# A change to a kernel

A Trainium2 kernel in Tile. Each change is traced through the code before it is run; then its result is given, and at the end why.

## The inputs

From the reference program:

~~~python
D_MODEL = 1024
BATCH = 1
SEQ = 512
DEPTH = 2
GRID_W = 64
CTX_LEN = 256
HEAD_DIM = 64
ROPE_BASE = 10000.0
EPS = 1e-6
NEG_INF = -1e30
ATTN_SCALE = HEAD_DIM ** -0.5
Q_BLOCK = 128
CHUNK = 128
A_GROUPS = 4
A_GROUP_DIM = 128
A_WIDTH = A_GROUPS * A_GROUP_DIM
B_HEADS = 4
B_QK_WIDTH = 2 * B_HEADS * HEAD_DIM
B_V_DIM = 2 * HEAD_DIM
B_V_WIDTH = B_HEADS * B_V_DIM
KV_START = 2 * A_WIDTH + B_QK_WIDTH
EVEN_IN = 2 * A_WIDTH + 2 * B_QK_WIDTH + B_V_WIDTH
EVEN_OUT = A_WIDTH + B_V_WIDTH
C_HEADS = 16
C_KV_HEADS = 4
C_GROUP = C_HEADS // C_KV_HEADS
WINDOW = 128
C_Q_WIDTH = C_HEADS * HEAD_DIM
C_KV_WIDTH = C_KV_HEADS * HEAD_DIM
C_IN = C_Q_WIDTH + 2 * C_KV_WIDTH
FFN_HIDDEN = ((8 * D_MODEL + 3 * 256 - 1) // (3 * 256)) * 256
N_EVEN = (DEPTH + 1) // 2
N_ODD = DEPTH // 2
N_MIXERS = 2
EXPAND = 2
D_INNER = EXPAND * D_MODEL
HG_HEAD_DIM = 128
HG_HEADS = D_INNER // HG_HEAD_DIM
HG_CHUNK = 32
N_HG_LAYERS = (DEPTH + 1) // 2
MLA_NOPE_DIM = 128
MLA_ROPE_DIM = 64
def setup_inputs(seed=0):
    out = dict(first_inputs(seed))
    for name, value in second_inputs(seed + 1).items():
        if name != "x":
            out[name + "_2"] = value
    return out
def setup_inputs(seed=0):
    import zlib
    import numpy as np
    out = dict(_drawn_inputs(seed))
    spreads = {}
    factors = {'norm1_g': 8.0,
     'norm2_g': 6.494,
     'sgu_b': 3.498,
     'diff_lq1': 200.0,
     'diff_lk1': 4.092,
     'diff_lq2': 4.177,
     'diff_subln_g': 8.0,
     'odd_sink': 8.0,
     'final_g': 2.7,
     'mla_qa_norm_2': 3.384,
     'ada_b_2': 3.043}
    for name, (base, spread) in spreads.items():
        noise = np.random.default_rng([zlib.crc32(name.encode()), seed]).standard_normal(out[name].shape)
        drawn = base * np.exp(spread * noise) if base else spread * noise
        out[name] = __import__('jax').numpy.asarray(drawn.astype(out[name].dtype))
    for name, factor in factors.items():
        out[name] = (out[name] * factor).astype(out[name].dtype)
    return out
~~~

## The kernel

This version passes the check below. Parts that the changes do not touch are left out, as marked.

~~~python
import math
from collections import deque
from contextlib import ExitStack
import numpy as np
import concourse.bass as bass
import concourse.tile as tile
from concourse import mybir
from concourse._compat import with_exitstack
F32 = mybir.dt.float32
F32R = mybir.dt.float32r
I32 = mybir.dt.int32
AF = mybir.ActivationFunctionType
# ... lines 13 to 15 left out
TL, TC = 512, 256
T = TL + TC
# ... lines 18 to 26 left out
SMALL = {}
# ... lines 28 to 49 left out
class Kern:
# ... lines 51 to 73 left out
    def nm(self, s):
        self.n += 1
        return f"{s}_{self.n}"
# ... lines 77 to 88 left out
    def ps(self, shape, tag="pj", key=None):
        b = self.banks.popleft()
        self.own.setdefault((key or self.cur, tag), deque()).append(b)
        return self.pp.tile(shape, F32, tag=f"b{b}", bufs=1, name=self.nm(tag))
# ... lines 93 to 100 left out
    def run(self, streams, filler=None, limit=3):
        pending, active = deque(streams), []
        fill = [filler, 0.0, None] if filler is not None else None
        while pending or active:
            self.background()
            while pending and len(active) < limit:
                active.append([pending.popleft(), self.t, None])
# ... lines 108 to 142 left out
    def side(self, gen):
        self.sides.append([gen, 0.0, None, 0.0])
# ... lines 145 to 161 left out
    def take(self, tag, n):
        while self.live.get(tag, 0) + n > self.cap[tag]:
            yield lambda: self.live.get(tag, 0) + n <= self.cap[tag]
        self.live[tag] = self.live.get(tag, 0) + n
    def give(self, tag, n, key=None):
        self.live[tag] -= n
        own = self.own.get((key or self.cur, tag))
        for _ in range(min(n, len(own or ()))):
            self.banks.append(own.popleft())
# ... lines 171 to 197 left out
    def mm(self, out, lhsT, rhs, start, stop):
        n = 1
        for x in rhs.shape[1:]:
            n *= x
        m = lhsT.shape[1]
        c = 4 * n / 2.4
        if rhs.dtype == F32R:
            c = n / 2.4 if n >= 256 else c
        elif m <= 32:
            c = c / 4 + 24
        elif m <= 64:
            c = max(c / 2, 80)
        else:
            c = max(c, 218)
        self.t += c
        self.nc.tensor.matmul(out, lhsT=lhsT, rhs=rhs, start=start, stop=stop, skip_group_check=True)
# ... lines 214 to 227 left out
    def _ahead(self, nraw, nsp):
        while self.wq and len(self.wraw) < nraw:
# ... lines 230 to 233 left out
            self.wraw.append((src, v))
        while self.wraw and len(self.wsp) < nsp:
# ... lines 236 to 241 left out
            self.wsp.append((src, hi, lo))
# ... lines 243 to 253 left out
    def proj(self, srcs, acts, evac, cols=BOTH):
        KT = sum(x.shape[1] for x in srcs)
        yield from self.take("pj", len(cols))
        ps = [self.ps([128, c1 - c0]) for c0, c1 in cols]
        k = 0
        for src in srcs:
            hi, lo = self.weight(src)
            for kk in range(src.shape[1]):
                yield from self.until(lambda: acts[k] is not None)
                ah, al = acts[k]
                for i, (w, a) in enumerate(((hi, ah), (hi, al), (lo, ah))):
                    for p, (c0, c1) in zip(ps, cols):
                        self.mm(p, w[:, kk], self.av(a, c0, c1), k == 0 and i == 0, k == KT - 1 and i == 2)
# ... lines 267 to 271 left out
        self.give("pj", len(cols))
    def first(self, srcs, nm, evacs, gis=None):
# ... lines 274 to 278 left out
        yield from self.take("pj", n)
        ps = [{b: self.ps([128, size[b]]) for b in base} for _ in srcs]
# ... lines 281 to 283 left out
        for j, (gi, (c0, c1)) in enumerate(zip(gis, gs)):
            b = 0 if c1 <= TL else TL
            last = not any((0 if e <= TL else TL) == b for _, e in gs[j + 1:])
            for part in range(2):
                for k in range(KD):
                    yield from self.until(lambda: (nm.lo if part else nm.hi)[gi] > k)
                    a = self.av(nm.acts[k][part], c0, c1)
                    for m, (hi, lo) in enumerate(ws):
                        out = ps[m][b][:, c0 - b:c1 - b]
                        self.mm(out, hi[:, k], a, (m, b) not in begun, last and part == 1 and k == KD - 1)
                        begun.add((m, b))
                        if not part:
                            self.mm(out, lo[:, k], a, False, False)
# ... lines 297 to 299 left out
        self.give("pj", n)
    def proj_tok(self, srcs, acts, evac):
        ws = [self.weight(srcs[0])]
        self._ahead(3, 1)
        ws.append(self.weight(srcs[1]))
        for t in range(6):
            yield from self.take("pj", 1)
            pt = self.ps([128, 256])
            c = t * 128
            for k in range(8):
                ah, al = acts[k]
                hi, lo = ws[k // 4]
                for i, (a, w) in enumerate(((ah, hi), (ah, lo), (al, hi))):
                    self.mm(pt, self.av(a, c, c + 128), w[:, k % 4], k == 0 and i == 0, k == 7 and i == 2)
# ... lines 314 to 318 left out
            self.give("pj", 1)
    def square(self, acc, x, n, scale=1.0, last=False):
# ... lines 321 to 324 left out
        acc.append(sq)
# ... lines 326 to 330 left out
    def colsum(self, accs, n):
        nt = n // 128
        pcol = self.ps([128, len(accs), nt], "sc")
        for a, sqs in enumerate(accs):
            for i, sq in enumerate(sqs):
                for j in range(nt):
                    for b in range(4):
                        self.mm(pcol[32 * b:32 * b + 32, a, j:j + 1], sq[:, j * 128 + 32 * b:j * 128 + 32 * b + 32], self.ones[:, 0:1],
# ... lines 339 to 342 left out
    def spread(self, r):
        nt = r.shape[1]
        pb = self.ps([128, nt * 128], "sc")
        for j in range(nt):
            self.mm(pb[:, j * 128:(j + 1) * 128], r[:, j:j + 1].to_broadcast([128, 128]), self.ident, j == 0, True)
        return pb
    def rms(self, tiles, cols, dim):
# ... lines 350 to 354 left out
        yield from self.take("sc", 1)
# ... lines 356 to 359 left out
        self.give("sc", 1)
        yield from self.take("sc", 1)
        return self.spread(r)
    def norm(self, h, groups, l, gname, sc, sh, avail=None, gate=None, alloc=None, pre=None):
# ... lines 364 to 374 left out
        def group(gi):
# ... lines 376 to 390 left out
            yield from self.take("sc", 1)
# ... lines 392 to 395 left out
            if two:
                rs.append(self.rtile(n // 128))
# ... lines 398 to 403 left out
            self.give("sc", 1)
# ... lines 405 to 408 left out
            if nm.acts is None:
                nm.acts = alloc() if alloc is not None else [tuple(t[:, i * T:i * T + T] for i in range(2)) for t in (self.ac(dt=F32R) for _ in range(KD))]
            yield from self.take("sc", len(rs) + 2)
            rb = [self.spread(r) for r in rs]
            gv = box["gp"][:, :, 0] if two else g[:, :, v]
            tp = [self.ps([128, n], "sc") for _ in range(2)]
# ... lines 415 to 435 left out
            self.give("sc", len(rs) + 2)
# ... lines 437 to 446 left out
    def ada(self, first, pace):
# ... lines 448 to 452 left out
        def load():
            u = todo.popleft()
            if u < burst and u % 4 < 3:
                raw = [self.ac([128, 4, 256], name="wa")[:, :, :] for _ in range(2)]
# ... lines 457 to 461 left out
            raws.append(raw)
        for _ in range(4 if burst else 1):
            load()
        yield 3000
        for u in range(first, last):
# ... lines 467 to 470 left out
            yield from self.take("sc", 1)
            pa = self.ps([128, 256], "sc")
            for k in range(8):
                j = k % 4
                self.mm(pa[32 * j:32 * j + 32, :], cv[:, k, :], raw[k // 4][:, j, :], k < 4, k >= 4)
# ... lines 476 to 480 left out
            self.give("sc", 1)
            yield from self.take("sc", 1)
            pt = self.ps([128, 2, 128], "sc")
# ... lines 484 to 487 left out
            bo, _ = SMALL[f"ada_b{l}"]
# ... lines 489 to 492 left out
            self.give("sc", 1)
# ... lines 494 to 525 left out
    def lead_order(out, groups):
# ... lines 527 to 529 left out
        for _ in range(groups - 1):
# ... lines 531 to 533 left out
    def out_lead(self, w, acts, evac, groups, count):
        g = groups[0]
        yield from self.take("pj", 4)
        ps = [self.ps([128, g[1] - g[0]]) for _ in range(4)]
        for u in range(2):
            for m in range(4):
                hi, lo = self.weight(w[m][u])
                for kk in range(8):
# ... lines 542 to 544 left out
                    for i, (wt, a) in enumerate(((hi, ah), (hi, al), (lo, ah))):
                        self.mm(ps[m], wt[:, kk], self.av(a, *g), k == 0 and i == 0, k == 15 and i == 2)
# ... lines 547 to 549 left out
                if u:
                    evac(m, g)(ps[m])
                    count[0] = m + 1
                    self.give("pj", 1)
# ... lines 554 to 574 left out
    def ffn(self, ws, nm, h, gate, cols, groups, count):
        nc = self.nc
        win, wout, _ = ws
# ... lines 578 to 610 left out
    def softmax_exp(self, parts, scale):
# ... lines 612 to 614 left out
        for i, (p, _) in enumerate(parts):
# ... lines 616 to 621 left out
        yield sum(p.shape[1] for p, _ in parts) * 1.04 + 300
        sums = self.tiny(n, "sums")
        for i, (p, o) in enumerate(parts):
            nc.scalar.activation(o, p, AF.Exp, bias=nm, scale=scale, accum_out=sums[:, i:i + 1])
        yield sum(p.shape[1] for p, _ in parts) * 0.85 + 600
# ... lines 627 to 640 left out
    def even_mixer(self, ws, nm, evac, groups, count):
        nc = self.nc
        tok, fm, wout, _ = ws
        self.sguw = self.table("sguw", [128, 4, 128])
        lam = self.const([128, 1], "lam")
        pr = self.wide(64, "pr")
        e = self.tiny(2, "le")
        for i, (q, k) in enumerate((("lq1", "lk1"), ("lq2", "lk2"))):
            nc.vector.tensor_tensor(out=pr, in0=self.sm(q), in1=self.sm(k), op=ALU.mult)
            nc.vector.tensor_reduce(out=e[:, i:i + 1], in_=pr, axis=AX.X, op=ALU.add)
# ... lines 651 to 653 left out
        vt = [self.t6([128, 6, 256], name="v") for _ in range(2)]
# ... lines 655 to 659 left out
        def ev_u(pl, pc):
# ... lines 661 to 663 left out
            u.append(t)
# ... lines 665 to 687 left out
        def ev_qk(dst):
            def ev(pl, pc):
# ... lines 690 to 692 left out
                dst.append(d)
# ... lines 694 to 698 left out
        def chunk_mlp(g):
            yield from self.take("pj", 2)
            pmL, pmC = self.ps([128, 4, 128]), self.ps([128, 2, 128])
            for n in range(6):
                pm = pmL[:, n] if n < 4 else pmC[:, n - 4]
                self.mm(pm, vt[g // 2][:, n, (g % 2) * 128:(g % 2) * 128 + 128], self.sguw[:, g], n in (0, 4), True)
            o, _ = SMALL["sgub"]
# ... lines 706 to 711 left out
            self.give("pj", 2)
# ... lines 713 to 718 left out
        def ev_vv(t, pt):
            if t == 0:
                vv.append(self.t6([128, 6, 256], name="vv"))
# ... lines 722 to 724 left out
        buf = [self.ac() for _ in range(4)]
# ... lines 726 to 732 left out
        def unit(p, qb):
            lat = qb < 4
            qs = slice(qb * 128, qb * 128 + 128)
# ... lines 736 to 742 left out
            for i in range(2):
# ... lines 744 to 746 left out
                yield from self.take("sc", 1 + lat)
                if lat:
                    pl = self.ps([128, TL], "sc")
                    self.mm(pl, q[p][r0:r0 + 64, qs], k[p][r0:r0 + 64, :TL], True, True)
                    parts.append((pl, pt[:, :TL]))
                pc = self.ps([128, TC], "sc")
                self.mm(pc, q[p][r0:r0 + 64, qs], k[p][r0:r0 + 64, TL:T], True, True)
                parts.append((pc, pt[:, TL:T]))
                yield 100
                r_.append((yield from self.softmax_exp(parts, ATTN_SCALE)))
                self.give("sc", 1 + lat)
                pt_.append(pt)
# ... lines 759 to 768 left out
            yield from self.take("pj", 1 + lat)
# ... lines 770 to 780 left out
            self.give("pj", 1 + lat)
            yield from self.take("pj", 1)
            po = self.ps([128, 128])
            for n in range(n0, 6):
                self.mm(po, aT[:, n], vv[p // 2][:, n, (p % 2) * 128:(p % 2) * 128 + 128], n == n0, n == 5)
            yield 100
            on, ss, _ = st[p]
            aTs.append(aT)
# ... lines 789 to 791 left out
            self.give("pj", 1)
            st[p][2] += 1
        def finish(p):
            yield lambda: st.get(p, [0, 0, 0])[2] == 6
            on, ss, _ = st[p]
            rs = self.tiny(6, "ors")
            self.rsqrt(rs, ss, 1.0 / 128)
            yield 1500
            nc.vector.tensor_tensor(out=on, in0=on, in1=rs.unsqueeze(2).to_broadcast([128, 6, 128]), op=ALU.mult)
            yield 900
            for c0, w in ((0, 4), (4, 2)):
                yield from self.take("pj", 1)
                pT = self.ps([128, w, 128])
                for n in range(w):
                    self.tr(pT[:, n], on[:, c0 + n])
                nc.vector.tensor_scalar(out=yt[p][:, c0 * 128:(c0 + w) * 128].rearrange("p (n c) -> p n c", c=128), in0=pT, scalar1=gsub, scalar2=None, op0=ALU.mult)
                yield 700
                self.give("pj", 1)
            st[p][2] = 7
        def splits():
            for g in range(4):
                yield from self.until(lambda: begun[0] == 24 and free[0] > 0)
                free[0] -= 1
                t = self.ac(dt=F32R).rearrange("p (a b) -> p a b", b=T)
                y[g] = self.split(u[g], None, t[:, 0], t[:, 1])
                yield 1000
            for p in range(4):
                yield from self.until(lambda: st[p][2] == 7 and st[3][2] >= 6)
                t = self.t6([128, 2, T], F32R, "y")
                y[4 + p] = self.split(yt[p], None, t[:, 0], t[:, 1])
                yield 1000
        streams = []
        for p in range(4):
            for qb in range(6):
                streams.append(unit(p, qb))
                if p and qb == 2:
                    streams.append(finish(p - 1))
        streams += [finish(3), splits()]
        self.run(streams, self.out_proj(lambda k: [wout[k]], y, evac, groups, count), limit=4)
    def odd_order(self):
        A = self.A
        fm = [A["odd_fm"][m] for m in range(10)]
        tok = [A["odd_tok"][0, i] for i in range(2)]
        out = [A["odd_out"][m] for m in range(KD)]
        return tok, fm, out, fm[8:] + tok + fm[:8] + out + out
    def odd_mixer(self, ws, nm, evac, groups, count):
        nc = self.nc
        tok, fm, wout, _ = ws
        self.wmask = self.table("wmask", [128, 2, 128])
        k, q = [], []
        def temps():
            t = self.tg("yy", [128, 2, TL])
            return t[:, 0], t[:, 1]
        def ev_k(pl, pc):
            k.append(self.t3([128, T], name="k"))
            x, xs = temps()
            nc.scalar.copy(x, pl)
            nc.scalar.copy(k[-1][:, TL:], pc)
            self.rope(k[-1][:, :TL], x, xs)
        def ev_q(pl):
            x, xs = temps()
            nc.scalar.copy(x, pl)
            q.append(self.tg("q", [128, TL]))
            self.rope(q[-1], x, xs)
        v = [self.t3([128, 3, 256], name="v") for _ in range(2)]
        def ev_v(t, pt):
            nc.scalar.copy(v[t // 3][:, t % 3], pt)
        self.drain(self.first(fm[8:], nm, [ev_k, ev_k]))
        acts = nm.acts
        self.drain(self.proj_tok(tok, acts, ev_v))
        for m in range(8):
            self.drain(self.proj([fm[m]], acts, ev_q, (LAT,)))
        so, _ = SMALL["sink"]
        yy = [self.tg("yy", [128, 2, TL], F32R) for _ in range(8)]
        yh = [(t[:, 0], t[:, 1]) for t in yy]
        free = deque(self.ac()[:, :1280].rearrange("p (i n c) -> p i n c", i=2, c=128) for _ in range(8))
        done = [0, 0]
        self.cap = {"sc": OD[0], "pj": OD[1]}
        def unit(pr, b, j):
            t0 = max(b - 1, 0)
            mid = 0 < b < 3
            c = 4 * pr + j
# ... lines 874 to 892 stand in the diff
                e = sA[i][:, 3 if b == 0 else 2]
                nc.vector.tensor_tensor(out=e, in0=e, in1=self.wmask[:, 1 if b == 0 else 0], op=ALU.add)
                nc.vector.tensor_reduce(out=mx[:, i, 0:1], in_=sA[i].rearrange("p a b -> p (a b)"), axis=AX.X, op=ALU.max)
            m = mx[:, :, 0]
            if mid:
                for i in range(2):
                    nc.vector.tensor_tensor(out=sB[i], in0=sB[i], in1=self.wmask[:, 1], op=ALU.add)
                    nc.vector.tensor_reduce(out=mx[:, i, 1:2], in_=sB[i], axis=AX.X, op=ALU.max)
                m2 = self.tiny(2, "m2")
                nc.vector.tensor_tensor(out=m2, in0=m, in1=mx[:, :, 1], op=ALU.max)
                m = m2
            nm = self.tiny(2, "nm")
            nc.vector.scalar_tensor_tensor(out=nm, in0=m, scalar=ATTN_SCALE, in1=sink, op0=ALU.mult, op1=ALU.max)
            nc.vector.tensor_scalar(out=nm, in0=nm, scalar1=-1.0, scalar2=None, op0=ALU.mult)
            sums = self.tiny(6, "sums").rearrange("p (a b) -> p a b", b=3)
            ds = self.tiny(2, "ds")
            nc.vector.tensor_tensor(out=ds, in0=nm, in1=sink, op=ALU.add)
            yield 2600 if mid else 2000
            yield from self.until(lambda: len(free) > 1)
            P = free.popleft()
            PT = free.popleft()
            P, Pb, PT, PTb = [P[:, 0], P[:, 1]], P, [PT[:, 0], PT[:, 1]], PT
            for i in range(2):
                nc.scalar.activation(P[i][:, 0:4], sA[i], AF.Exp, bias=nm[:, i:i + 1], scale=ATTN_SCALE, accum_out=sums[:, i, 0:1])
                if mid:
# ... lines 918 to 924 stand in the diff
            else:
                nc.vector.tensor_tensor(out=tot, in0=sums[:, :, 0], in1=sums[:, :, 2], op=ALU.add)
            r = self.tiny(2, "r")
            nc.vector.reciprocal(r, tot)
            for i in range(2):
                yield from self.take("pj", 1)
                pT = self.ps([128, 4, 128])
                for n in range(4):
                    self.tr(pT[:, n], P[i][:, n])
                (nc.vector.tensor_copy if i else nc.scalar.copy)(PT[i][:, 0:4], pT)
                yield 800
                self.give("pj", 1)
            if mid:
                yield from self.take("pj", 1)
                pT = self.ps([128, 2, 128])
                for i in range(2):
                    self.tr(pT[:, i], P[i][:, 4])
                (nc.vector.tensor_copy if j % 2 else nc.scalar.copy)(PTb[:, :, 4], pT)
                yield 600
                self.give("pj", 1)
            free.append(Pb)
            yield from self.take("pj", 1)
            pr_ = self.ps([128, 2, 128])
            po, rb = pr_[:, 0], pr_[:, 1]
            for i in range(2):
                self.mm(rb[64 * i:64 * i + 64], r[:, i:i + 1].to_broadcast([128, 64]), self.ident, True, True)
            for n, t in enumerate(keys):
                for i in range(2):
                    self.mm(po[64 * i:64 * i + 64], v[t // 3][:, t % 3, (2 * pr + i) * 64:(2 * pr + i) * 64 + 64], PT[i][:, n], False, n == nk - 1)
            yield 100
            bs = slice(b * 128, b * 128 + 128)
            free.append(PTb)
            rs = self.sq128()
            nc.scalar.copy(rs, rb)
            o = self.sq128()
            nc.vector.tensor_tensor(out=o, in0=po, in1=rs, op=ALU.mult)
            self.split(o, None, yh[c][0][:, bs], yh[c][1][:, bs])
            yield 500
            self.give("pj", 1)
            done[b // 2] += 1
        def out():
            yield from self.until(lambda: done[0] == 16)
            yield from self.out_proj(lambda k: [wout[k]], yh, evac, groups[:1], count)
        self.run([unit(pr, b, j) for b0 in (0, 2) for pr in range(2) for b in (b0, b0 + 1) for j in range(4)], out(), limit=OD[2])
        self.cap = {"pj": 4, "sc": 4}
        for kk in range(KD):
            self.drain(self.proj([wout[kk]], yh, evac(kk, groups[1]), (groups[1],)))
            count[1] = kk + 1
    def hg_order(self):
        A = self.A
        fm = [[A["hg_fm"][h, i] for i in range(4)] for h in range(16)]
        tok = [[A["hg_tok"][p, i] for i in range(2)] for p in range(8)]
        out = [[A["hg_out"][m][:, 0:8], A["hg_out"][m][:, 8:16]] for m in range(KD)]
        order = []
        for h in range(16):
            order += [fm[h][0], fm[h][1], fm[h][2]]
            if h % 2 == 0:
                order += tok[h // 2]
            order.append(fm[h][3])
        return tok, fm, out, order + self.lead_order(out, 2)
    def hgrn(self, ws, nm, out):
        nc, A = self.nc, self.A
        tok, fm, _, _ = ws
        self.hgm = self.table("hgm", [128, 6, 32])
        lg = self.sm("lb")
        ex = self.const([128, 32], "lbx")
        nc.vector.tensor_tensor(out=ex, in0=lg, in1=lg, op=ALU.subtract)
        nc.scalar.activation(ex, ex, AF.Exp)
        rc = self.const([128, 32], "lbr")
        nc.vector.reciprocal(rc, ex)
        nc.vector.tensor_tensor(out=ex, in0=ex, in1=rc, op=ALU.mult)
        lb = self.const([128, 32], "lbv")
        nc.vector.tensor_tensor(out=lb, in0=ex, in1=ex, op=ALU.subtract)
        om = self.const([128, 32], "lbo")
        nc.vector.tensor_scalar(out=om, in0=lb, scalar1=-1.0, scalar2=1.0, op0=ALU.mult, op1=ALU.add)
        dram = [self.dp.tile([128, T], F32, tag=f"hga{h}", name=f"hga{h}") for h in range(16)]
        last = {}
        hd = [dict() for _ in range(16)]
        vp = {}
        stage = {"proj": -1, "free": -1}
# ... lines 1005 to 1012 left out
        def ev_f(h, d):
            def ev(pl, pc):
# ... lines 1015 to 1020 left out
                for sl, p in ((slice(0, TL), pl), (slice(TL, T), pc)):
# ... lines 1022 to 1026 left out
        def ev_v(p):
            def ev(t, pt):
                if t == 0:
                    vp[p] = [self.t3([128, 3, 256], name="hv") for _ in range(2)]
# ... lines 1031 to 1063 left out
        def build():
            yield from self.until(lambda: "z" in stage)
            for h in range(16):
# ... lines 1067 to 1080 left out
                else:
                    t = [self.t3([128, T], F32R, "sp") for _ in range(2)]
# ... lines 1083 to 1088 left out
    def hgrn_head(self, e, vm):
# ... lines 1090 to 1098 left out
        def diag(x, y, out):
            for n in range(6):
                for j in range(4):
                    t0 = n * 128 + 32 * j
                    self.mm(out(n, j), x[:, t0:t0 + 32], y(t0), n in (0, 4) if out is dS else n == 0, True)
# ... lines 1104 to 1109 left out
        yield from self.take("sc", 1)
        p0 = self.ps([128, 6, 32], "sc")
        diag(ks, lambda t0: q[:, t0:t0 + 32], lambda n, j: p0[32 * j:32 * j + 32, n])
        P = Pt
        pd, pS = p0, None
        for li, c in enumerate((1, 2, 4, 8, 16, 32, 64)):
# ... lines 1116 to 1119 left out
            yv = lambda t0: self.apv(QP, t0, [[2 * c, 16 // c], [T + c, 2], [1, c]])
# ... lines 1121 to 1127 left out
            if c < 16:
# ... lines 1129 to 1134 left out
                self.give("sc", 1)
                yield from self.take("sc", 1)
                pd = self.ps([128, 6, 32], "sc")
                diag(xc, yv, lambda n, j: pd[32 * j:32 * j + 32, n])
            elif c == 16:
                sel(li, pd)
                yield 300
                self.give("sc", 1)
                yield from self.take("sc", 2)
                pS = [self.ps([128, 4, 128], "sc"), self.ps([128, 2, 128], "sc")]
                diag(xc, lambda t0: self.apv(QP, t0, [[2 * c, 1], [T + c, 2], [1, c]]), dS)
            else:
                for n in range(6):
                    for j in range(128 // c):
                        s0, t0 = n * 128 + c * j, n * 128 + c * (j ^ 1)
                        self.mm(pS[n // 4][c * j:c * j + c, n % 4, c * (j ^ 1):c * (j ^ 1) + c],
                                e["KR"][:, j % 2, s0:s0 + c], e["QP"][:, 1 - j % 2, t0:t0 + c], False, True)
# ... lines 1152 to 1162 left out
        self.give("sc", 2)
        for j in range(4):
            rows = slice(32 * j, 32 * j + 32)
            msk = self.hgm[rows, 5].bitcast(I32).unsqueeze(1).to_broadcast([32, 6, 32])
            nc.vector.copy_predicated(sT[rows, :, 32 * j:32 * j + 32], msk, dg[rows])
        orders = ((4, 5, 0, 1, 2, 3), (5, 4, 3, 2, 1, 0))
        S = {}
        for d in range(2):
# ... lines 1171 to 1173 left out
            for i0 in (0, 3):
                ns = od[i0:i0 + 3][:5 - i0]
                yield from self.take("sc", 1)
                pk = self.ps([128, 3, 128], "sc")
# ... lines 1178 to 1182 left out
                self.give("sc", 1)
                yield from self.take("sc", 1)
                pu = self.ps([128, 3, 128], "sc")
                for i, n in enumerate(ns):
                    self.mm(pu[:, i], kt[:, i], vm[n], i == 0, True)
# ... lines 1188 to 1196 left out
                self.give("sc", 1)
        yield from self.take("sc", 2)
        po = [self.ps([128, 4, 128], "sc"), self.ps([128, 2, 128], "sc")]
        for n in range(6):
            out = po[n // 4][:, n % 4]
            ops = [(sT[:, n], vm[n])]
            for d in range(2):
                if (d, n) in S:
                    ops.append((e["QP"][:, 1 - d, n * 128:n * 128 + 128], S[d, n]))
            for i, (l, r) in enumerate(ops):
                self.mm(out, l, r, n in (0, 4) and i == 0, i == len(ops) - 1)
            yield 0
        on = self.t3([128, 6, 128], name="hon")
# ... lines 1210 to 1213 left out
        self.give("sc", 2)
# ... lines 1215 to 1223 left out
        for c0, w in ((0, 4), (4, 2)):
            yield from self.take("sc", 1)
            pT = self.ps([128, w * 128], "sc")
            for n in range(w):
                self.tr(pT[:, n * 128:n * 128 + 128], on[:, c0 + n])
            sl = slice(c0 * 128, (c0 + w) * 128)
            nc.vector.scalar_tensor_tensor(out=a[:, sl], in0=pT, scalar=self.sm("ognorm"), in1=e["z"][:, sl], op0=ALU.mult, op1=ALU.mult)
            yield 700
            self.give("sc", 1)
# ... lines 1233 to 1240 left out
    def mla_acts(self):
        ts = [self.ac(dt=F32R) for _ in range(8)]
# ... lines 1243 to 1248 left out
    def mla(self, ws, nm, out):
        nc, A = self.nc, self.A
        wkv, wqa, wz, _, _ = ws
# ... lines 1252 to 1262 left out
        def ev_qa(pl):
            qa.append(self.t2([128, TL], name="qa"))
# ... lines 1265 to 1279 left out
        def projections():
# ... lines 1281 to 1283 left out
            PTs.extend(self.t6([128, 6, 256], F32R, "PT") for _ in range(2))
# ... lines 1285 to 1289 left out
        def knorm():
            yield from self.until(lambda: "kv" in box)
            kn = self.t3([128, T], name="kn")
            for c0, c1 in BOTH:
# ... lines 1294 to 1296 left out
                self.give("sc", 1)
# ... lines 1298 to 1300 left out
            for c0, w in ((0, 4), (4, 2)):
                yield from self.take("pj", 1)
# ... lines 1303 to 1307 left out
                self.give("pj", 1)
# ... lines 1309 to 1315 left out
        def qnorm():
            rb = yield from self.rms(qa, LAT, 256)
            qn = []
            for i in range(2):
                o, _ = SMALL["qan"]
                nc.vector.scalar_tensor_tensor(out=qa[i], in0=qa[i], scalar=self.small[:, o + i:o + i + 1], in1=rb, op0=ALU.mult, op1=ALU.mult)
                qn.append(self.split2(qa[i]))
            yield 1500
            self.give("sc", 1)
# ... lines 1325 to 1327 left out
        def pair(pr):
            yield from self.until(lambda: used[0] >= 2 * pr - 2 and (pr == 0 or pr - 1 in pairs))
            wi = self.tg("wi", [128, 1280])
            nc.sync.dma_start(out=wi, in_=A["mla_i"][pr])
            yield 3500
            M = []
            for i in range(2):
                yield from self.take("pj", 1)
                pm = self.ps([128, 2, 128])
                for kt in range(2):
                    c = 256 + i * 256 + kt * 128
                    self.mm(pm[:, kt], wi[:, c:c + 128], wi[:, i * 128:i * 128 + 128], kt == 0, True)
                Mt = self.t2([128, 2, 2, 128], F32R, "M")
                yield 100
                M.append(self.split(pm, None, Mt[:, 0], Mt[:, 1]))
                yield 800
                self.give("pj", 1)
# ... lines 1345 to 1348 left out
            yield from self.take("pj", 1)
            pq = self.ps([128, TL])
            for kt in range(2):
                w = slice(256 + kt * 128, 384 + kt * 128)
                for i, (a, b) in enumerate(((wvh, qn[kt][0]), (wvh, qn[kt][1]), (wvl, qn[kt][0]))):
                    self.mm(pq, a[:, w], b, kt == 0 and i == 0, kt == 1 and i == 2)
# ... lines 1355 to 1358 left out
            self.give("pj", 1)
            self.rope(x, x, self.t2([128, TL], name="xs"))
            yield 4000
            q2 = [self.t2([128, TL], F32R, "q2") for _ in range(2)]
            for i in range(2):
                rows, other = slice(64 * i, 64 * i + 64), slice(64 - 64 * i, 128 - 64 * i)
                nc.scalar.copy(q2[i][rows], x[rows])
                nc.vector.tensor_tensor(out=q2[i][other], in0=x[rows], in1=q2[i][rows].bitcast(F32), op=ALU.subtract)
            pairs[pr] = (M, wvh, wvl, q2)
        def prep(h):
            pr, i = h // 2, h % 2
            yield from self.until(lambda: pr in pairs and used[0] >= h - 1)
            mh, ml = pairs[pr][0][i]
            qn = box["qn"]
            yield from self.take("pj", 1)
            pa = self.ps([128, TL])
            for kt in range(2):
                for j, (w, x) in enumerate(((mh, qn[kt][0]), (mh, qn[kt][1]), (ml, qn[kt][0]))):
                    self.mm(pa, w[:, kt], x, kt == 0 and j == 0, kt == 1 and j == 2)
# ... lines 1378 to 1380 left out
            self.give("pj", 1)
            heads[h] = qa_
        free = [4]
        def unit(h, qb):
            pr, i = h // 2, h % 2
# ... lines 1386 to 1389 left out
            q2 = pairs[pr][3]
            rows = slice(64 * i, 64 * i + 64)
            qs = slice(qb * 128, qb * 128 + 128)
            yield from self.take("sc", 2)
            sl, sc = self.ps([128, TL], "sc"), self.ps([128, TC], "sc")
            for s, ks in ((sl, slice(0, TL)), (sc, slice(TL, T))):
                self.mm(s, qah[:, qs], knh[:, ks], True, False)
                self.mm(s, qah[:, qs], knl[:, ks], False, False)
                self.mm(s, qal[:, qs], knh[:, ks], False, False)
                self.mm(s, q2[i][:, qs], kp2[:, ks], False, False)
                self.mm(s, q2[i][rows, qs], kpl[rows, ks], False, True)
# ... lines 1401 to 1406 left out
            self.give("sc", 2)
# ... lines 1408 to 1419 left out
            cs = slice(qb % 2 * 128, qb % 2 * 128 + 128)
            for g in range(2):
                yield from self.take("pj", 1)
# ... lines 1423 to 1430 left out
                self.give("pj", 1)
            cnt[key] = cnt.get(key, 0) + 1
        def av(h, hf):
            pr, i = h // 2, h % 2
# ... lines 1435 to 1438 left out
            _, wvh, wvl, _ = pairs[pr]
            yield from self.take("pj", 1)
            po = self.ps([128, 256])
            for n in range(6):
                for j, (w, x) in enumerate(((kth, PTh), (kth, PTl), (ktl, PTh))):
                    self.mm(po, w[:, n], x[:, n], n == 0 and j == 0, n == 5 and j == 2)
# ... lines 1445 to 1449 left out
            self.give("pj", 1)
            yield from self.until(lambda: h in zt and (h | 1) in zt)
            yield from self.take("pj", 1)
            pv = self.ps([128, 256])
            w = slice(i * 128, i * 128 + 128)
            for j, (a, x) in enumerate(((wvh, oh), (wvh, ol), (wvl, oh))):
                self.mm(pv, a[:, w], x, j == 0, j == 2)
            yield 100
            z = zt[h][:, hf * 256:hf * 256 + 256]
            nc.vector.tensor_tensor(out=z, in0=pv, in1=z, op=ALU.mult)
            yield 500
            self.give("pj", 1)
            if hf == 1:
                if h < 14:
                    nc.sync.dma_start(out=dram[h], in_=zt[h])
                used[0] = h + 1
        self.drain(self.first(wqa, nm, [ev_qa, ev_qa], [0]))
        streams = [qnorm(), pair(0), knorm(), prep(0)]
        for h in range(16):
            if h % 2 == 0 and h < 14:
                streams.append(pair(h // 2 + 1))
            if h < 15:
                streams.append(prep(h + 1))
            streams += [unit(h, 0), unit(h, 1), av(h, 0), unit(h, 2), unit(h, 3), av(h, 1)]
        res = [None] * 16
        def build():
            yield from self.until(lambda: "z" in box)
            for h in range(16):
                if h >= 8:
                    yield from self.until(lambda: used[0] >= 16)
                if h >= 14:
                    a = zt[h]
                else:
                    a = self.t2([128, TL], name="ma")
                    nc.sync.dma_start(out=a, in_=dram[h])
                    yield 2000 if h in (0, 8) else 0
                if h < 8:
                    t = self.ac(dt=F32R)
                    res[h] = self.split(a, None, t[:, :TL], t[:, TL:2 * TL])
                else:
                    res[h] = self.split2(a)
                yield 800
        self.side(build())
        self.run(streams, projections(), limit=LIM)
    def post(self, y, groups, l, gname, xsrc, avail, count, store=None):
        nc = self.nc
        box = {}
        def group(gi):
            c0, c1 = groups[gi]
            n = c1 - c0
            v = 0 if c1 <= TL else 1
            acc = []
            for k in range(KD):
                yield from self.until(lambda: avail(gi, k))
                yield 700 if k < KD - 1 else 300
                self.square(acc, y[k][:, c0:c1], n, last=k == KD - 1)
            yield 1300
            yield from self.take("sc", 1)
            pcol = self.colsum([acc], n)
            r = self.rtile(n // 128)
            self.rsqrt(r, pcol[:, 0], 1.0 / D)
            if "g" not in box:
                yield from self.until(lambda: self.adone[l] >= 24)
                g = box["g"] = self.const([128, 8, 2], self.nm("gg"))
                nc.vector.tensor_tensor(out=g, in0=self.mod[l][:, 16:24, :], in1=self.sm(gname).unsqueeze(2).to_broadcast([128, 8, 2]), op=ALU.mult)
            g = box["g"]
            yield 1700
            self.give("sc", 1)
            yield from self.take("sc", 1)
            rb = self.spread(r)
            for k in range(KD):
                x = self.np.tile([128, TL], F32, tag="sq", bufs=4, name=self.nm("xr"))[:, :n]
                nc.sync.dma_start(out=x, in_=xsrc(k, c0, c1))
                o = y[k][:, c0:c1]
                nc.vector.scalar_tensor_tensor(out=o, in0=o, scalar=g[:, k, v:v + 1], in1=rb, op0=ALU.mult, op1=ALU.mult)
                nc.vector.tensor_tensor(out=o, in0=o, in1=x, op=ALU.add)
                count[gi] = k + 1
                if store is not None:
                    store(k, c0, c1)
                yield 200
            yield 1000
            self.give("sc", 1)
        for gi in range(len(groups)):
            self.side(group(gi))
LIM = 8
OD = (5, 3, 4, 2)
PHASES = ("L0a", "L0b", "L1a", "L1b", "F", "H", "M")
@with_exitstack
def net(ctx, tc, A, phases=PHASES, pace=20000):
    nc = tc.nc
    K = Kern(tc, A, ctx)
    K.load_consts()
    h = [K.th([128, T], name="h") for _ in range(KD)]
    K.cv = [K.silu_c("cv1"), K.silu_c("cv2")]
    K.mod = [K.const([128, n, 2], f"mod{l}") for l, n in enumerate((48, 48, 24, 24))]
    K.xd = K.dp.tile([KD, 128, TL], F32, tag="xd", name="xd")
    K.xd2 = K.dp.tile([KD, 128, TL], F32, tag="xd2", name="xd2")
    K.side(K.ada(K.ADA[{"L0a": 0, "L0b": 0, "L1a": 1, "L1b": 1, "F": 2, "M": 3}[phases[0]]], pace))
    K.background()
    for k in range(KD):
        nc.sync.dma_start(out=h[k], in_=A["hT"][k])
    w = {}
    for name, order in (("L0a", K.even_order), ("L0b", lambda: K.ffn_order(0)), ("L1a", K.odd_order), ("L1b", lambda: K.ffn_order(1)),
                        ("H", K.hg_order), ("M", K.mla_order)):
        if name in phases:
            w[name] = order()
            K.want(*w[name][-1])
    K._ahead(3, 1)
    K.load_consts2()
    def done(count):
        return lambda gi, k: count[gi] > k
    def resid(l, i):
        return lambda k, g: K.residual(h, K.mod[l][:, 8 * i:8 * i + 8, :], k, (g,))
    def copy_to(y):
        def evac(k, g):
            def ev(p):
                if y[k] is None:
                    y[k] = K.th([128, T], name="y")
                nc.scalar.copy(y[k][:, g[0]:g[1]], p)
            return ev
        return evac
    def start(name):
        return name == phases[0]
    nm = None
    if start("L0a"):
        nm = K.norm(h, BOTH, 0, "n1g0", 1, 0)
    if "L0a" in phases:
        count = [0, 0]
        nxt = None
        with K.phase("e", t6=6, u=4, rt=5, sguw=1) as K.sb:
            nxt = K.norm(h, BOTH, 0, "n2g0", 4, 3, done(count), gate=lambda: count[1] == KD) if "L0b" in phases else None
            K.even_mixer(w["L0a"], nm, resid(0, 2), BOTH, count)
        nm = nxt
    if start("L0b"):
        nm = K.norm(h, BOTH, 0, "n2g0", 4, 3)
    if "L0b" in phases:
        count1 = [0, 0]
        with K.phase("f0", hid=7, sil=3) as K.sb:
            nxt = K.norm(h, BOTH, 1, "n1g1", 1, 0, done(count1)) if "L1a" in phases else None
            K.need(0, 48)
            K.drain(K.ffn(w["L0b"], nm, h, K.mod[0][:, 40:48, :], BOTH, BOTH, count1))
        nm = nxt
    if start("L1a"):
        nm = K.norm(h, BOTH, 1, "n1g1", 1, 0)
    if "L1a" in phases:
        count2 = [0, 0]
        with K.phase("o", t3=4, q=8, yy=8, wmask=1) as K.sb:
            nxt = K.norm(h, HALVES, 1, "n2g1", 4, 3, done(count2), gate=lambda: count2[1] > 0) if "L1b" in phases else None
            K.odd_mixer(w["L1a"], nm, resid(1, 2), HALVES, count2)
        nm = nxt
    if start("L1b"):
        nm = K.norm(h, HALVES, 1, "n2g1", 4, 3)
    G3 = (CTX,) + HALVES
    count3 = [KD, 0, 0]
    def pre_h(avail):
        for k in range(KD):
            nc.sync.dma_start(out=h[k][:, TL:], in_=A["c2T"][k])
        return K.norm(h, G3, 2, "pre0", 1, 0, avail, pre=K.sm("fg"), gate=lambda: count3[1] > 0)
    if "L1b" in phases:
        with K.phase("f1", hid=7, sil=3) as K.sb:
            nxt = pre_h(done(count3)) if "H" in phases else None
            K.need(1, 48)
            K.drain(K.ffn(w["L1b"], nm, h, K.mod[1][:, 40:48, :], (LAT,), HALVES, _Tail(count3)))
        nm = nxt
    if start("F"):
        count3[1:] = [KD, KD]
        nm = pre_h(None)
    if "H" in phases:
        with K.phase("hg", t6=6, t3=8, dg=2, kt=1, hgm=1) as K.sb:
# ... lines 1619 to 1654 left out
def _prep(x):
# ... lines 1656 to 1670 left out
    qh = [kv * 4 + g for pr in range(2) for g in range(4) for kv in (2 * pr, 2 * pr + 1)]
# ... lines 1672 to 1683 left out
    S = np.zeros((128, NSMALL), np.float32)
# ... lines 1685 to 1751 left out
~~~

## The check

Each version is built for the chip and then run in the instruction-level simulator with its race detector on. The run must end, and the outputs must be finite and agree with the reference within bounds. A version can fail by a data race, a semaphore race, a deadlock, NaN or inf, wrong values, a read of memory that it has not written, or a refusal by the build. The simulator fills memory that was never written with NaN and refuses most reads of bytes that still belong to an earlier tile. Tile gives a tile its slot at its first write; tiles of one tag take their slots in the order in which the code first writes them, while other ready work may be reordered; a deadlock over slots is found when the kernel is built.

## Change 1, to the kernel above

~~~diff
--- before.py
+++ after.py
@@ -874,19 +874,21 @@
             keys = [4, 5, t0, t0 + 1] + ([t0 + 2] if mid else [])
             nk = len(keys)
             sink = self.small[:, so + 2 * c:so + 2 * c + 2]
-            yield from self.take("sc", 2 + 2 * mid)
-            sA = []
-            sB = []
-            for i in range(2):
+            yield from self.take("sc", 2 + mid)
+            sA = [self.ps([128, 4, 128], "sc") for _ in range(2)]
+            sB = self.ps([128, 2, 128], "sc") if mid else None
+            def score(i, out, k0, k1, start):
                 rows = slice(64 * i, 64 * i + 64)
-                qv = q[c][rows, b * 128:b * 128 + 128]
-                sA.append(self.ps([128, 4, 128], "sc"))
-                sf = sA[i].rearrange("p a b -> p (a b)")
-                self.mm(sf[:, 0:256], qv, k[pr][rows, TL:T], True, True)
-                self.mm(sf[:, 256:512], qv, k[pr][rows, t0 * 128:t0 * 128 + 256], False, True)
-                if mid:
-                    sB.append(self.ps([128, 128], "sc"))
-                    self.mm(sB[i], qv, k[pr][rows, (t0 + 2) * 128:(t0 + 3) * 128], True, True)
+                self.mm(out, q[c][rows, b * 128:b * 128 + 128], k[pr][rows, k0:k1], start, True)
+            if mid:
+                score(0, sB[:, 0], (t0 + 2) * 128, (t0 + 3) * 128, True)
+            score(1, sA[1][:, 0:2], TL, T, True)
+            score(0, sA[0][:, 0:2], TL, T, True)
+            score(1, sA[1][:, 2:4], t0 * 128, t0 * 128 + 256, False)
+            score(0, sA[0][:, 2:4], t0 * 128, t0 * 128 + 256, False)
+            if mid:
+                score(1, sB[:, 1], (t0 + 2) * 128, (t0 + 3) * 128, False)
+                sB = [sB[:, 0], sB[:, 1]]
             yield 100
             mx = self.tiny(4, "mx").rearrange("p (a b) -> p a b", b=2)
             for i in range(2):
@@ -918,7 +920,7 @@
                     nc.scalar.activation(P[i][:, 4], sB[i], AF.Exp, bias=nm[:, i:i + 1], scale=ATTN_SCALE, accum_out=sums[:, i, 1:2])
             nc.scalar.activation(sums[:, :, 2], ds, AF.Exp)
             yield 2500 if mid else 1700
-            self.give("sc", 2 + 2 * mid)
+            self.give("sc", 2 + mid)
             tot = self.tiny(2, "tot")
             if mid:
                 nc.vector.tensor_reduce(out=tot, in_=sums, axis=AX.X, op=ALU.add)
~~~

### Trace

1. Hunk by hunk.
Hunk 1, `take("sc", 2 + mid)`: the reservation for a middle unit falls from 4 banks to 3.
Hunk 1, `sA = [self.ps([128, 4, 128], "sc") for _ in range(2)]`: two full banks, both allocated before any score matmul.
Hunk 1, `sB = self.ps([128, 2, 128], "sc") if mid else None`: one bank of which 1 KiB is used, in place of two banks.
Hunk 1, `score(...)`: the same q and k slices in a new issue order, with new start flags for sB.
Hunk 1, `sB = [sB[:, 0], sB[:, 1]]`: two views for the later readers.
Hunk 2, `give("sc", 2 + mid)`: the return count follows the take.

2. Do counts and banks agree? For b=0 or 3, mid is False, so `2 + mid` is 2 and two `ps` calls follow. For b=1 or 2, it is 3 and three calls follow. `give` pops `min(n, len(own))` from the stream's own deque, so 2 or 3 banks return and none stay behind. The caps are sc 5 and pj 3, 8 in all, equal to the eight banks, so `banks.popleft()` finds one. The counts close.

3. Can the smaller take admit more units than before? Two edge units already held 2+2=4 of 5. Now a middle and an edge unit may hold 3+2=5, while two middle units need 6 and do not fit. At most two units stand between take and give, as before, and `limit=OD[2]` still bounds streams at 4. The tiles of `tiny` come from a pool whose depth is left out, but the largest number of units in that stage is unchanged. P and PT are taken under `len(free) > 1`: eight buffers, four units, two each. No new circular wait appears.

4. Shapes and operands. `sA[1][:, 0:2]` is [128,2,128], 256 columns; `k[pr][rows, TL:T]` is [64,256]. `sA[1][:, 2:4]` matches `k0=t0*128`, `k1=t0*128+256`. `sB[:, 0]` is [128,128] against a 128-column k slice. For b=1, t0=0 and the slice is 256:384; for b=2, t0=1 and it is 384:512, inside TL. `mm` multiplies `rhs.shape[1:]`, and rhs is still 2-D. Both operands of one matmul begin at partition 0 or both at 64. The largest output is 256 fp32 columns. Everything is legal.

5. Are the has_written bits right? sA[i]: the context part has start True and clears all four quadrants of that bank; the latent part has start False on disjoint columns, whose bits are clear, so it overwrites. That is the earlier pairing. sB: `score(0, sB[:, 0], ..., True)` clears the bank, M=128 covering all quadrants, and sets columns 0-127. `score(1, sB[:, 1], ..., False)` finds columns 128-255 clear and overwrites stale data. The order between these two matters, and both write one bank of one tile, so queue order keeps them in sequence.

6. Can the two writes of sB be in flight together? i=0 contracts rows 0-63 and i=1 rows 64-127, so they are different row tiles, both reaching all 128 output partitions. The Trainium skill's PSUM page says two TensorE writes from different row tiles into one bank and quadrant at once collide. This is the new hazard, since the earlier code gave each i its own banks. No semaphore stands between them.

7. The queue for b=1 by hand, with rows and bank:
- M1 rows 0, sB, 128 columns
- M2 rows 64, sA1, 256
- M3 rows 0, sA0, 256
- M4 rows 64, sA1, 256
- M5 rows 0, sA0, 256
- M6 rows 64, sB, 128
Neighbours that may overlap are M1/M2 (sB, sA1), M2/M3 (sA1, sA0), M3/M4 (sA0, sA1), M4/M5 (sA1, sA0) and M5/M6 (sA0, sB). Each pair is on different banks. M3 streams through the rows M1 used, so it begins behind M1's stream. The skill's TensorE page says matmuls start and end in program order. M6 therefore starts no earlier than M5, which itself follows M3's 256 columns on rows 0-63. fp32 is charged four times the columns in `mm`, so over 400 ns of M3 lie between M1's stream and M6, more than the array's drain. On the machine the two sB writes do not overlap.

8. Could that spacing be lost? It could if the scheduler places M6 right behind M1 because the sA banks are not yet released. Those tags come from banks already passed through `give`, whose readers stand earlier in code, and M2 to M5 precede M6 in code. The printed lines do not fix the scheduler's choice, and whether a detector accepts row order in place of a semaphore is likewise unseen. This suspicion is reduced, not excluded.

9. For b=0 or 3 the order is sA1, sA0, sA1, sA0 with no sB. Each bank has one row tile only, so neither hazard arises.

10. Readers. `e = sA[i][:, 3 if b == 0 else 2]` adds the mask in place, then `tensor_reduce` reads sA[i]. With mid, sB[i] is masked, reduced, then read by `activation(P[i][:, 4], sB[i], ...)`. Two Vector halves and two Scalar halves now share one bank. The Exp calls read `nm`, which depends on both maxima and so on every Vector access to sB. The next owner of the bank waits for the tile's release after both activations. Vector and Scalar cannot meet in that bank.

11. Values. Column n of P still follows `keys = [4, 5, t0, t0+1, t0+2]`: sA holds the first four and sB[i] the fifth. No column is read unwritten, since P[:, 4] and the `sums` slot 1 are used only with mid. `tot` for edge units adds slots 0 and 2 only.

12. Weighing. Counts, flags, shapes and readers close. The riskiest new access is `score(1, sB[:, 1], ...)` into the bank written from rows 0-63. It is held apart by `score(0, sA[0][:, 0:2], TL, T, True)`, which occupies the first row tile after M1 and starts before M6. The remaining danger is a PSUM conflict reported because no semaphore separates the two row tiles, possible through reordering or a strict detector. The forecast is a pass, with that conflict as the only serious alternative.

Verdict before the run: it passes the check (chance of passing: 60 in 100).

### Result

The version failed with a data race.

~~~text
PsumBankConflict: PSUM bank conflict (core 0): PE WRITE(sc_1632_9966) and the earlier PE WRITE(sc_1632_9966) both use PSUM bank 7, partitions 0-31, and nothing orders them: the earlier instruction is PE instruction #6247 and engine PE is only synchronized with PE instructions through #6230. PSUM collision: two Tensor Engine matmuls from different row tiles (stationary operands at SBUF partitions 0 and 64, tiling mode 64x128) write the same PSUM bank quadrant (partitions 0-127 and 0-127) without ordering. The PE array runs different row tiles of one tiling mode concurrently; on trn2 this is NRT error 1004 (PSUM_COLLISION) at 4 or more fp32 columns per matmul and silently wrong sums at 1-2 columns.
Prior Instruction I-9967 :  PE Matmult out=[dt.float32@sc_1632_9966_set:[[256, 128], [1, 128]]] in=[dt.float32@k_1493_9198_set+256:[[768, 64], [1, 128]], dt.float32@q_1518_9440_set+128:[[512, 64], [1, 128]]] start_tensor_calc=True stop_tensor_calc=True tile_size=(64, 128) tile_position=(0, 0) 
Current Instruction I-9972 :  PE Matmult out=[dt.float32@sc_1632_9966_set+128:[[256, 128], [1, 128]]] in=[dt.float32@k_1493_9198_set+49408:[[768, 64], [1, 128]], dt.float32@q_1518_9440_set+32896:[[512, 64], [1, 128]]] start_tensor_calc=False stop_tensor_calc=True tile_size=(64, 128) tile_position=(64, 0)  update:S[PE_49]++1
~~~

## Trying a fix

Step 6 found it: I-9967 is `score(0, sB[:, 0], ...)` at tile_position (0, 0), I-9972 is `score(1, sB[:, 1], ...)` at (64, 0), both in bank 7. Step 7's timing orders nothing: PE is synchronized only through #6230, before #6247. A completion wait between them is needed.

~~~diff
--- before.py
+++ after.py
@@ -883,4 +883,5 @@
             if mid:
                 score(0, sB[:, 0], (t0 + 2) * 128, (t0 + 3) * 128, True)
+                nc.vector.tensor_tensor(out=sB[:, 0], in0=sB[:, 0], in1=self.wmask[:, 1], op=ALU.add)
             score(1, sA[1][:, 0:2], TL, T, True)
             score(0, sA[0][:, 0:2], TL, T, True)
@@ -898,6 +899,6 @@
             m = mx[:, :, 0]
             if mid:
+                nc.vector.tensor_tensor(out=sB[1], in0=sB[1], in1=self.wmask[:, 1], op=ALU.add)
                 for i in range(2):
-                    nc.vector.tensor_tensor(out=sB[i], in0=sB[i], in1=self.wmask[:, 1], op=ALU.add)
                     nc.vector.tensor_reduce(out=mx[:, i, 1:2], in_=sB[i], axis=AX.X, op=ALU.max)
                 m2 = self.tiny(2, "m2")
~~~

The mask add on `sB[:, 0]` waits for the first sB matmul, and the second, in the same bank, waits for that add. Vector thus carries the order between row tiles. Each half is still masked once, and the bits of columns 128-255 remain clear for `start` False. No bank or SBUF space is added. The risk is that Tile fails to order the Vector write and the PE write on disjoint columns; its bank tracking makes that unlikely. Chance of passing: 88 in 100.

The patched version passed the check.

The pass confirms that the patched code meets the check with three banks per middle unit; it was not run on a chip. The patch cures the fault: the second sB write waits for a Vector add that waits for the first. It gives up the freedom to issue that write before the add has ended, and PE work queued behind it waits too. The packed bank and the score order of the change remain.

## Why change 1 failed

The deciding rule is in the message and in the Trainium skill's PSUM page: different row tiles may not access one bank at the same time, and software must synchronize them. Four matmuls in between are not synchronization. Before the change, `sB.append(self.ps([128, 128], "sc"))` gave each head its own bank, so each score bank of a unit had one row tile and needed no wait.

On a chip, an overlap would give error 1004 at 128 columns. Whether this pair overlaps is not run. The four matmuls between and the in-order start and end of matmuls make it unlikely, but the skill does not offer such spacing as a guarantee, so harm is unclear.

The trace in hindsight. Step 5 is right about what it asks: "both write one bank of one tile, so queue order keeps them in sequence". That order settles the has_written bits, but it does not settle the collision.

Step 6 then found the exact pair and wrote "No semaphore stands between them". Step 7 went wrong first: it replaced the missing semaphore with a duration estimate (M3's 256 columns at four passes, about 427 ns) and concluded that the writes do not overlap. The estimate may hold, but step 7 stated its result as certain, and spacing in time is not an order that the code enforces.

Step 8 left open whether the detector accepts row order, and step 12 repeated the error of step 7 by calling the second sB write "held apart" by an intervening matmul, and forecast a pass. The check looks for accesses that nothing orders. In the patched version the same two writes share the bank and pass, with a Vector add between them that waits for the first write and that the second write waits for.

Step 8's worry about the scheduler does not decide the result, because the code's own order has no wait between the pair either. The deciding steps that hold are 5 for the bits and 6 for the hazard.

To carry over. When a change packs outputs of matmuls from different row tiles of one tiling mode, such as those whose operands start at SBUF partitions 0 and 64, into one PSUM bank and quadrant, look for a completion wait, direct or through another engine, that leads from the first write to the second, or an explicit drain between them. Queue order and intervening matmuls on other banks do not supply it.
